# A change to a kernel

A Trainium2 kernel in raw Bass. Each change is traced through the code before it is run; then its result is given, and at the end why.

## The inputs

From the reference program:

~~~python
D_MODEL = 1024
BATCH = 1
SEQ = 256
DEPTH = 2
CTX_LEN = 256
GRID_W = 64
N_MIXERS = 4
Q_BLOCK = 128
ROPE_THETA = 10000.0
NORM_EPS = 1e-6
N_MOD = 9
D_FF = 2816
NEG_INF = -1e30
DA_QK_DIM = 64
DA_HEADS = D_MODEL // (2 * DA_QK_DIM)
DA_V_DIM = 2 * DA_QK_DIM
DA_QKV = 2 * DA_HEADS * 2 * DA_QK_DIM + DA_HEADS * DA_V_DIM
GA_HEAD_DIM = 128
GA_HEADS = D_MODEL // GA_HEAD_DIM
GA_KV_HEADS = 2
MLA_HEADS = 16
MLA_Q_RANK = 256
MLA_KV_RANK = 128
MLA_NOPE_DIM = 64
MLA_ROPE_DIM = 32
MLA_V_DIM = 64
SWA_HEAD_DIM = 64
SWA_HEADS = D_MODEL // SWA_HEAD_DIM
SWA_KV_HEADS = 2
WINDOW = 128
BAND = Q_BLOCK + 2 * WINDOW
DEPTH_2 = 1
HEAD_DIM = 64
DSA_GROUPS = ((128, 1), (512, 4), (2048, 16))
DSA_HEADS_PER_GROUP = 4
DSA_HEADS = DSA_HEADS_PER_GROUP * len(DSA_GROUPS)
MOBA_HEADS = 8
MOBA_BLOCK = 256
MOBA_TOPK = 3
MOBA_Q_CHUNK = 64
D_FF_2 = ((8 * D_MODEL // 3 + 127) // 128) * 128
DSA_WIDTH = DSA_HEADS * HEAD_DIM
MOBA_WIDTH = MOBA_HEADS * HEAD_DIM
EPS = 1e-6
NEG = -1e30
def setup_inputs(seed=0):
    out = dict(first_inputs(seed))
    for name, value in second_inputs(seed + 1).items():
        if name != "x":
            out[name + "_2"] = value
    return out
def setup_inputs(seed=0):
    import zlib
    import numpy as np
    out = dict(_drawn_inputs(seed))
    spreads = {}
    factors = {'da_subln': 4.321,
     'ga_q_norm': 8.0,
     'ga_k_norm': 8.0,
     'norm_ffn1_2': 8.0,
     'norm_mix_2': 8.0,
     'norm_ffn2_2': 23.447,
     'norm_final_2': 8.123}
    for name, (base, spread) in spreads.items():
        noise = np.random.default_rng([zlib.crc32(name.encode()), seed]).standard_normal(out[name].shape)
        drawn = base * np.exp(spread * noise) if base else spread * noise
        out[name] = __import__('jax').numpy.asarray(drawn.astype(out[name].dtype))
    for name, factor in factors.items():
        out[name] = (out[name] * factor).astype(out[name].dtype)
    return out
~~~

## The kernel

This version passes the check below. Parts that the changes do not touch are left out, as marked.

~~~python
import numpy as np
import concourse.bass as bass
import concourse.mybir as mybir
D = 1024
CH = D // 128
CTX, SEQ = 256, 256
TOK = CTX + SEQ
FULL, LAT = slice(0, TOK), slice(CTX, TOK)
DFF = 2816
FCH = DFF // 128
EPS = 1e-6
MASKED = -1e30
GRID_W = 64
THETA = 10000.0
RING = 4
TW = 1024
DA_HEADS, DA_QK = 8, 64
GA_HEADS, GA_KV, GA_DIM = 8, 2, 128
# ... lines 19 to 22 left out
MODS = 9 * CH
ADA_SLOTS = 4
# ... lines 25 to 27 left out
ADA_FREE = 4
# ... lines 29 to 39 left out
def sub_blocks():
# ... lines 41 to 49 left out
    assert at == 2 * MODS
    body_tiles = {"ffn": 2 * FCH, "da": 3 * DA_HEADS, "ga": 2 * GA_KV + GA_HEADS, "b2": 30 + 3 * CH}
    out, t, f = [], 0, 0
    for n, (kind, tok_in, tok_out, layer, part) in enumerate(spec):
        b = {"n": n, "kind": kind, "tok": tok_in, "tok_out": tok_out, "layer": layer, "part": part,
             "t_body": t, "t_out": t + body_tiles[kind], "f": f, "ada": ada.get(n, (0, 0, 0))}
        b["out_tiles"] = 3 * CH if kind == "ffn" else CH
        t = b["t_out"] + b["out_tiles"]
        f += kind == "ffn"
        out.append(b)
# ... lines 60 to 65 stand in the diff
        nonlocal t, idx
        it = {"what": what, "s": s, "g": g, "tok": tok, "t": t, "idx": idx, "norm": False, "rope": False, **more}
        t, idx = t + 1, idx + 1
        return it
    if kind == "da":
        for h in range(DA_HEADS):
            items = [item("q", h, 0, FULL, rope=True, par=h % 2), item("k", h, 0, FULL, rope=True, par=h % 2),
                     item("v", h, 0, FULL, par=h % 2)]
            sets.append({"s": h, "items": items, "q": items[:1], "k": items[1:2], "v": items[2:],
                         "units": [{"qt": qt, "keys": keys, "ocol": qt * 128} for qt, keys in
# ... lines 76 to 87 left out
    else:
        for s in range(6):
            ng = 3 if s < 2 else 1
            items = [item(w, s, g, LAT, par=s % 2) for g in range(ng) for w in "qkv"]
            sets.append({"s": s, "items": items, "q": items[0::3], "k": items[1::3], "v": items[2::3],
                         "units": [{"qt": qt, "j": j, "keys": 128 * (qt + 1), "ocol": (2 * j + qt) * 128}
                                   for j in (0, 1) for qt in (1, 0)]})
    for st in sets:
        st["first_unit"] = U
        for u in st["units"]:
            u.update(U=U, set=st, tiles=u["keys"] // 128)
# ... lines 99 to 106 stand in the diff
            turns += 1
        if op == "rot":
            ropes += 1
            x["rope_n"] = ropes
        if op == "ss":
            norms += 1
# ... lines 113 to 118 stand in the diff
        u["turns"] = []
        for a in range(0, len(u["blocks"]), 4):
            u["turns"].append(turns)
            add("T", (u, a, min(a + 4, len(u["blocks"]))))
        u["turn"] = turns - 1
    def add_part(part):
        nonlocal clock
        add("proj", part)
        clock += 1
        it, _, k1 = part
        if k1 == CH:
            if it["norm"] or it["rope"] or it["what"] == "v":
                pending.append(("ss" if it["norm"] else "rot" if it["rope"] else "vtr", it, clock + 2))
    def prepare(n):
        op, it, _ = pending.pop(n)
# ... lines 134 to 137 left out
        for n, (_, _, due) in enumerate(pending):
# ... lines 139 to 141 left out
    def prepare_all(of):
        while True:
            n = next((n for n, (_, it, _) in enumerate(pending) if any(it is o for o in of)), None)
            if n is None:
                return
            prepare(n)
    def parts(s):
        return [(it, k, k + 2) for it in sets[s]["items"] for k in range(0, CH, 2)] if s < len(sets) else []
    ahead = 2 if kind == "ga" else 1
    for s in range(ahead):
        ps = parts(s)
        if s == 0:
            ps[:CH] = [ps[n // 2 + n % 2 * (CH // 2)] for n in range(CH)]
        for part in ps:
# ... lines 156 to 163 stand in the diff
        if u:
# ... lines 165 to 170 stand in the diff
        if 1 <= U <= len(units):
# ... lines 172 to 177 stand in the diff
                prepare_all(st["q"] + st["k"])
# ... lines 179 to 184 stand in the diff
                prepare_all(old["set"]["v"])
            add("PV", old)
            if old["U"] == old["set"]["last_unit"]:
                if old["set"]["s"]:
                    prepare_all(sets[old["set"]["s"] - 1:old["set"]["s"]])
# ... lines 190 to 199 stand in the diff
    F32, F32R = mybir.dt.float32, mybir.dt.float32r
    ACT, ALU, AX = mybir.ActivationFunctionType, mybir.AluOpType, mybir.AxisListType
    BLOCKS, N_TILES = sub_blocks()
    EXP_SET, SILU_SET, SIG_SET = "natural_log_exp_and_others", "silu_and_others", "sigmoid_and_others"
    base = (nc.sbuf_base + 63) // 64 * 64
    H0 = base
# ... lines 206 to 208 left out
    MISC0 = RING0 + 3 * RING * TW * 4
# ... lines 210 to 216 left out
    take, _ = region(H0)
    h = take("h", [CH, TOK])
    take, _ = region(U0)
    u_hi, u_lo = take("u_hi", [CH, TOK], F32R), take("u_lo", [CH, TOK], F32R)
    take, _ = region(U0)
    y = take("y", [CH, TOK])
    take, _ = region(U0)
    final = take("final", [CH, SEQ])
    take, _ = region(GU0)
    gu_hi, gu_lo = take("gu_hi", [FCH, TOK], F32R), take("gu_lo", [FCH, TOK], F32R)
    take, _ = region(U0)
    ada_first = take("ada_first", [ADA_FIRST, D])
    lam_t = take("lam_t", [2, DA_QK])
    take, _ = region(GU0 + FCH * TOK * 4)
    ada_prod = take("ada_prod", [6, D])
    take, _ = region(GU0 + (FCH - ADA_FREE) * TOK * 4)
    ada_hi = take("ada_hi", [2, D])
    take, _ = region(GU0 + (2 * FCH - ADA_FREE) * TOK * 4)
    ada_lo = take("ada_lo", [2, D])
    take, _ = region(U0 + CH * TOK * 4)
    ada_out = take("ada_out", [ADA_SLOTS, D])
    take, _ = region(GU0)
# ... lines 239 to 249 left out
    o_hi, o_lo = take("o_hi", [CH, TOK], F32R), take("o_lo", [CH, TOK], F32R)
# ... lines 251 to 259 left out
    take, _ = region(MIX0 - (2 * SEQ + 2 * 768 + 2 * 768 + 2048) * 4)
    sig_a, sig_b, mg = take("sig_a", [2, SEQ]), take("sig_b", [2, SEQ]), take("mg", [2, SEQ])
    take, _ = region(RING0)
# ... lines 263 to 272 left out
    sq = take("sq", [2, TOK])
# ... lines 274 to 279 left out
    psum = nc.alloc_psum_tensor("psum", [128, 8, 512], F32)
    PVB, SSY, SSH = 2, 6, 7
    TURN = (3, 7)
# ... lines 283 to 288 left out
    hi_ready, lo_ready, tile_used = sem("hi_ready"), sem("lo_ready"), sem("tile_used")
# ... lines 290 to 294 left out
    h_ready, hsq_ready, hsq_used = sem("h_ready"), sem("hsq_ready"), sem("hsq_used")
# ... lines 296 to 299 left out
    y_evac, ysq_ready, yacc_ready, yss_ready = sem("y_evac"), sem("ysq_ready"), sem("yacc_ready"), sem("yss_ready")
    sqsum_zero, ymul_ready, ymul_pool = sem("sqsum_zero"), sem("ymul_ready"), sem("ymul_pool")
    out_ready, out_done = sem("out_ready"), sem("out_done")
    MS = {}
    for kind in ("da", "ga", "b2"):
        MS[kind] = {name: sem(f"{kind}_{name}") for name in (
# ... lines 306 to 308 left out
    sig_ready, gate_part, gate_sum, mhi_ready, merged_ready = (sem("sig_ready"), sem("gate_part"), sem("gate_sum"),
                                                               sem("mhi_ready"), sem("merged_ready"))
    LO0, USED0, PAIR0, ADA0 = RING, RING, 2, 2
# ... lines 312 to 314 left out
        both = [(slice(0, CTX), 2 * b["layer"] + 1), (LAT, 2 * b["layer"])]
# ... lines 316 to 329 left out
    plans = {b["kind"]: mixer_plan(b["kind"], b["t_body"]) for b in BLOCKS if b["kind"] != "ffn"}
# ... lines 331 to 336 left out
    def latents(it):
        n = width(it["tok"])
        off = it.get("place", it["g"]) * SEQ + n - SEQ
        return (q_st if it["what"] == "q" else k_st)[:, it["par"], off:off + SEQ]
    def v_tile(it, kt):
        off = it["g"] * SEQ + kt * 128
        return v_st[:, it["par"], off:off + 128]
    def scores_of(kind, u):
        b0 = 4 + 2 * (u["U"] % 2)
        if kind == "da":
# ... lines 347 to 352 stand in the diff
        return S[f"turn_free{turn % 2}"], turn // 2 + 1
    def slope_col(kind, u, g):
        s = u["set"]["s"]
        n = DSA_HPG * g + 2 * s + u["j"] if s < 2 else len(DSA_GROUPS) * DSA_HPG + 2 * (s - 2) + u["j"]
        c = COL["slopes"] + n
        return col[:, c:c + 1]
    def lag_of(kind):
        return 1 if kind == "da" else 2
    def exps_through(kind, U):
        return (2 if kind == "da" else 1) * (U + 1)
# ... lines 363 to 365 left out
    def _(sp):
# ... lines 367 to 369 left out
        for s, count in enumerate(ADA_GROUPS):
            sp.dma_start(ada_first[:, at:at + count, :],
                         A["ada_w"][at:at + count].rearrange("n p c -> p n c")).then_inc(ada_landed[s], 16)
# ... lines 373 to 376 left out
        def load_ada(phase, n, slot, i=0, per=0):
            sp.wait_ge(m_done, i * per + (n - ADA_SLOTS + 1))
            src = A["ada_w"][bass.ds(i * per + n, 1)].rearrange("o p c -> p (o c)")
            sp.dma_start(ada_tile(phase, slot), src).then_inc(ada_landed[slot], 16)
        def load(src, t, slot, cols):
            sp.wait_ge(lo_ready, t + 1)
            sp.dma_start(w_raw[:, slot, 0:cols], src).then_inc(raw_landed[slot], 16)
        def load_whole(dram, t0, count, ada=None):
            loops = count // RING
            first = 0
            if ada:
                n0, first, _ = ada
                for x in range(RING):
                    load(dram[x], t0 + x, (t0 + x) % RING, TW)
                sp.wait_ge(tile_used, t0 + USED0)
# ... lines 392 to 418 left out
                            sp.wait_ge(tile_used, b["t_out"] + USED0)
# ... lines 420 to 424 left out
                sp.wait_ge(tile_used, b["t_body"] + USED0)
# ... lines 426 to 477 left out
                pool.tensor_tensor(u_lo[:, c, b["tok"]], full, u_hi[:, c, b["tok"]].bitcast(F32), ALU.subtract)\
# ... lines 479 to 484 left out
                rests(b["t_out"], b["t_out"] + b["out_tiles"], out_cols)
            else:
                rests(t, b["t_out"] + b["out_tiles"])
            if b["n"] + 1 < len(BLOCKS):
                t = b["t_out"] + b["out_tiles"]
# ... lines 490 to 494 left out
    def _(act):
        logs = [0]
        scalar = nc.scalar
        def head(t, slot, cols=TW, i=0, per=0):
# ... lines 499 to 505 left out
        def rstd_of(out, ss, scale, ready, freed=None):
# ... lines 507 to 521 left out
        def pre_norm(b):
# ... lines 523 to 526 left out
            for c in range(CH):
                if n:
                    act.wait_ge(h_ready, CH * (n - 1) + c + 1)
                if c >= 2:
                    act.wait_ge(hsq_used, CH * n + c - 1)
                scalar.activation(sq[:, c % 2, tok], h[:, c, tok], ACT.Square).then_inc(hsq_ready, 1)
            act.wait_ge(hsq_used, CH * n + CH)
            rstd_of(rstd[:, tok], psum[:, SSH, tok], 1.0 / D, rstd_h_ready)
        def modulate(b):
            n, tok = b["n"], b["tok"]
            for c in range(CH):
                act.wait_ge(v1_ready, CH * n + c + 1)
                if b["layer"] is None:
                    last = scalar.activation(u_hi[:, c, tok], v1[:, c % 4, tok], ACT.Copy)
                else:
                    if c % 2 and c >= 5:
                        act.wait_ge(u_ready[1], CH // 2 * n + c // 2 - 1)
                    for part, m in conds(b):
                        last = scalar.activation(u_hi[:, c, part], v1[:, c % 4, part], ACT.Identity, bias=shift_of(b, m, c))
                        if c % 2:
                            last = scalar.activation(ufull[:, c // 2 % 2, part], v1[:, c % 4, part], ACT.Identity,
                                                     bias=shift_of(b, m, c))
                last.then_inc(uhi_ready, 1)
        def ffn_body(b):
            tok, f, t0 = b["tok"], b["f"], b["t_body"]
            scalar.preload_act_table_set(SILU_SET)
            with act.Fori(0, FCH // 2) as i:
                for j in range(2):
                    gate, up = t0 + 2 * j, t0 + 2 * j + 1
# ... lines 556 to 562 left out
        def output(b):
            n, tok = b["n"], b["tok_out"]
            gated = b["layer"] is not None
            parts = out_parts(b["kind"])
            per = 4 * len(parts)
            def chunks(i, end):
                for j in range(4):
                    for p in range(len(parts)):
                        t = b["t_out"] + len(parts) * j + p
# ... lines 572 to 578 stand in the diff
                chunks(0, False)
                chunks(1, True)
            else:
                with act.Fori(0, 2) as i:
                    chunks(i, False)
            if gated:
                act.wait_ge(yss_ready, n + 1)
                rstd_of(rstd[:, tok], psum[:, SSY, tok], 1.0 / D, rstd_y_ready)
        def mixer(b):
            kind = b["kind"]
            S = MS[kind]
            order, _ = plans[kind]
            scale = {"da": DA_QK ** -0.5, "ga": GA_DIM ** -0.5, "b2": 1.0}[kind]
            normed, last_oss = 0, None
            ss_turn = {}
            for op, x, turn in order:
                if op == "proj":
                    x, _, k1 = x
# ... lines 597 to 601 left out
                    if x["norm"]:
# ... lines 603 to 606 left out
                        scalar.activation(n_sq[:, x["idx"] % 2, x["tok"]], src, ACT.Square).then_inc(S["proj_evac"], 1)
                    else:
                        s = HEAD64 ** -0.5 if kind == "b2" and x["what"] == "q" else 1.0
                        scalar.activation(dst, src, ACT.Copy, scale=s).then_inc(S["proj_evac"], 1)
                    refill(x["t"])
                elif op == "ss":
                    act.wait_ge(S["turn_ready"], turn + 1)
                    if normed:
                        act.wait_ge(S["normed"], normed)
# ... lines 616 to 636 left out
                elif op == "O":
                    act.wait_ge(S["pv_ready"], x["last_unit"] + 1)
                    s = x["s"]
                    if kind == "da":
# ... lines 641 to 643 left out
                        scalar.activation(o_sq[:, :], psum[:, PVB, :], ACT.Square).then_inc(S["osq_ready"], 1)
                    elif kind == "ga":
                        scalar.activation(o_hi[:, s, LAT], psum[:, pv_bank(kind, s), LAT], ACT.Copy).then_inc(S["ohi_ready"], 1)
                    else:
                        for j in range(2):
                            p = slice(64 * j, 64 * j + 64)
                            last = scalar.activation(y_hi[p, s, :], psum[p, PVB, 256 * j:256 * j + 256], ACT.Copy)
                        last.then_inc(S["ohi_ready"], 1)
                elif op == "oss":
                    act.wait_ge(S["turn_ready"], turn + 1)
                    rstd_of(rs[:, :], psum[:, TURN[turn % 2], :], 1.0 / 128, S["rs_ready"], turn_freed(S, turn))
                    act.wait_ge(S["on_ready"], x["s"] + 1)
                    scalar.activation(o_hi[:, x["s"], :], o_raw[:, :], ACT.Copy).then_inc(S["ohi_ready"], 1)
        def gates(b):
            scalar.preload_act_table_set(SIG_SET)
            t0 = b["t_body"] + 30
            with act.Fori(0, 2) as i:
# ... lines 661 to 667 stand in the diff
                    refill(t0 + 3 * j + 2, i, 12)
            scalar.preload_act_table_set(EXP_SET)
        for b in BLOCKS:
            pre_norm(b)
            if b["n"] == 0:
                for k, (n, c) in enumerate(FIRST_PRODUCTS):
# ... lines 674 to 676 left out
                for t in range(RING):
# ... lines 678 to 688 left out
    def _(dve):
        vec = nc.vector
# ... lines 691 to 704 left out
        vec.tensor_scalar(neg_lam, small[:, 6:7], -LAMBDA_INIT, None, ALU.add).then_inc(lam_ready, 1)
        def dot(tile, c, q, junk, out, i=0, per=0):
            dve.wait_ge(ada_dot, i * per + (q - 1 + ADA0))
# ... lines 708 to 721 left out
        def ada_tile_in(n, slot, i=0, steps=0):
            dve.wait_ge(ada_landed[slot], i * (16 * steps) + 16 * (2 + (n - ADA_FIRST) // ADA_SLOTS))
        n_coefs = [0]
        def ada_finish(n0, n1):
            dve.wait_ge(m_done, n1)
            for layer in range(2):
                for part in range(3):
                    scale, gate = (MODS * layer + (3 * part + w) * CH for w in (1, 2))
# ... lines 730 to 764 left out
        def modulate(b):
# ... lines 766 to 769 left out
            def rest(c):
                dve.wait_ge(uhi_ready, CH * n + c + 1)
                if b["layer"] is None:
                    last = vec.tensor_tensor(u_lo[:, c, tok], v1[:, c % 4, tok], u_hi[:, c, tok].bitcast(F32), ALU.subtract)
                else:
                    for part, m in conds(b):
                        last = vec.scalar_tensor_tensor(out=u_lo[:, c, part], in0=v1[:, c % 4, part], scalar=shift_of(b, m, c),
                                                        in1=u_hi[:, c, part].bitcast(F32), op0=ALU.add, op1=ALU.subtract)
                last.then_inc(u_ready[0], 1)
            for c in range(CH):
                if c >= 4:
                    dve.wait_ge(u_ready[c % 2], CH // 2 * n + c // 2 - 1)
                for part, m in conds(b):
                    last = vec.scalar_tensor_tensor(out=v1[:, c % 4, part], in0=h[:, c, part], scalar=norm_gain(b, m, c),
                                                    in1=rstd[:, part], op0=ALU.mult, op1=ALU.mult)
                last.then_inc(v1_ready, 1)
# ... lines 786 to 788 left out
        def ffn_body(b):
            tok, f = b["tok"], b["f"]
            n0, first, _ = b["ada"]
            def steps(i, skip):
                for j in range(2):
# ... lines 794 to 799 left out
                    t0 = b["t_body"] + 4 * skip
                    dve.wait_ge(silu_ready, i * 2 + (m0 + 1))
                    dve.wait_ge(tile_used, i * 4 + (t0 + 2 * j + 2 + USED0))
                    vec.tensor_tensor(s_up[:, j, tok], s_up[:, j, tok], psum[:, 2 * j + 1, tok], ALU.mult)\
                       .then_inc(g_ready, 1)
                    dve.wait_ge(g_ready, i * 2 + (m0 + 1 + PAIR0))
# ... lines 806 to 810 left out
            if first:
                with dve.Fori(0, first) as i:
                    steps(i, 0)
                ada_finish(n0, n0 + 4 * first)
            with dve.Fori(0, FCH // 2 - first) as i:
                steps(i, first)
        def output(b):
            n, tok = b["n"], b["tok_out"]
            parts = len(out_parts(b["kind"]))
            if b["layer"] is None:
                weight = 1.0 if b["part"] == 1 else 0.5
                with dve.Fori(0, 2) as i:
# ... lines 823 to 829 stand in the diff
            dve.wait_ge(sqsum_zero, n + 1)
            n1 = b["ada"][0] + 4 * b["ada"][1]
            with dve.Fori(0, 2) as i:
                for j in range(4):
                    if b["ada"][2]:
                        for x in range(2):
                            m, slot = n1 + 2 * j + x, (2 * j + x) % ADA_SLOTS
                            ada_tile_in(m, slot, i, 2)
                            ada(ada_tile("output", slot), m, 0, i, 8)
                    dve.wait_ge(tile_used, i * (4 * parts) + (b["t_out"] + parts * (j + 1) + USED0))
                    dve.wait_ge(ysq_ready, i * 4 + (CH * n + j + 1 + PAIR0))
                    dve.wait_ge(yacc_ready, i * 4 + (CH * n + j + PAIR0))
                    vec.tensor_tensor(sqsum[:, tok], sqsum[:, tok], sq[:, j % 2, tok], ALU.add).then_inc(yacc_ready, 1)
# ... lines 843 to 849 stand in the diff
            dve.wait_ge(rstd_y_ready, n + 1)
            own = [c for c in range(CH) if c not in POOL_MUL]
            def add(c):
                if c in POOL_MUL:
                    dve.wait_ge(ymul_pool, len(POOL_MUL) * n + POOL_MUL.index(c) + 1)
                else:
                    dve.wait_ge(ymul_ready, len(own) * n + own.index(c) + 1)
                vec.tensor_tensor(h[:, c, tok], h[:, c, tok], y[:, c, tok], ALU.add).then_inc(h_ready, 1)
            dve.wait_ge(y_evac, CH * n + CH + PAIR0)
            added = 0
            for c in own:
                vec.tensor_tensor(y[:, c, tok], y[:, c, tok], rstd[:, tok], ALU.mult).then_inc(ymul_ready, 1)
# ... lines 862 to 869 left out
        def mixer(b):
            kind = b["kind"]
            S = MS[kind]
            order, _ = plans[kind]
# ... lines 874 to 878 left out
            def combine(u):
# ... lines 880 to 888 left out
                if kind != "da":
                    vec.tensor_scalar(out, prob[:, U % 2, 0:n], stat[:, U % 4, 6:7], None, ALU.mult).then_inc(S["pc_ready"], 1)
# ... lines 891 to 902 left out
            for op, x, turn in order:
# ... lines 904 to 907 left out
                    vec.scalar_tensor_tensor(out=item_stage(x), in0=item_stage(x), scalar=gain, in1=rs[:, x["tok"]],
                                             op0=ALU.mult, op1=ALU.mult).then_inc(S["normed"], 1)
# ... lines 910 to 926 left out
                elif op == "S":
# ... lines 928 to 930 left out
                    if kind == "b2":
# ... lines 932 to 935 left out
                        for g in range(ng):
                            vec.scalar_tensor_tensor(out=sbias[:, U % 2, g * n:g * n + n], in0=dist[:, d0 + g * n:d0 + g * n + n],
                                                     scalar=slope_col(kind, x, g), in1=scores_of(kind, x)[:, g * n:g * n + n],
                                                     op0=ALU.mult, op1=ALU.add).then_inc(S["biased"], 1)
# ... lines 940 to 949 left out
                elif op == "T":
                    u, _, _ = x
                    t_turn[u["U"]] = u["turn"]
                elif op == "O":
                    dve.wait_ge(S["pv_ready"], x["last_unit"] + 1)
                    s = x["s"]
                    if kind == "da":
                        dve.wait_ge(S["osq_ready"], s + 1)
                        if s:
                            dve.wait_ge(S["olo_ready"], s)
                        vec.tensor_scalar(o_raw[:, :], psum[:, PVB, :], col[:, COL["subln"]:COL["subln"] + 1],
                                          1.0 - LAMBDA_INIT, ALU.mult, ALU.mult).then_inc(S["o_evac"], 1)
                        continue
                    dve.wait_ge(S["ohi_ready"], s + 1)
                    if kind == "ga":
                        vec.tensor_tensor(o_lo[:, s, LAT], psum[:, pv_bank(kind, s), LAT], o_hi[:, s, LAT].bitcast(F32), ALU.subtract)\
                           .then_inc(S["olo_ready"], 1)
                    else:
                        for j in range(2):
                            p = slice(64 * j, 64 * j + 64)
                            last = vec.tensor_tensor(y_lo[p, s, :], psum[p, PVB, 256 * j:256 * j + 256],
                                                     y_hi[p, s, :].bitcast(F32), ALU.subtract)
                        last.then_inc(S["olo_ready"], 1)
                elif op == "oss":
                    s = x["s"]
                    dve.wait_ge(S["rs_ready"], s + 1)
                    dve.wait_ge(S["o_evac"], s + 1)
                    vec.tensor_tensor(o_raw[:, :], o_raw[:, :], rs[:, :], ALU.mult).then_inc(S["on_ready"], 1)
                    dve.wait_ge(S["ohi_ready"], s + 1)
                    vec.tensor_tensor(o_lo[:, s, :], o_raw[:, :], o_hi[:, s, :].bitcast(F32), ALU.subtract)\
                       .then_inc(S["olo_ready"], 1)
        def gates(b):
# ... lines 982 to 988 stand in the diff
                    vec.tensor_tensor(sig_b[:, j % 2, :], sig_b[:, j % 2, :], psum[:, bank + 3, 0:SEQ], ALU.mult)\
                       .then_inc(gate_part, 1)
                    dve.wait_ge(gate_part, i * 4 + (j + 1))
                    vec.tensor_tensor(mg[:, j % 2, :], sig_a[:, j % 2, :], sig_b[:, j % 2, :], ALU.add).then_inc(gate_sum, 1)
                    dve.wait_ge(gate_sum, i * 4 + (j + 1))
                    hi = mg_hi[:, bass.ds(i * 4 + j, 1), :].rearrange("p o t -> p (o t)")
# ... lines 995 to 997 left out
                    vec.tensor_tensor(lo, mg[:, j % 2, :], hi.bitcast(F32), ALU.subtract).then_inc(merged_ready, 1)
# ... lines 999 to 1008 left out
        for c in range(CH):
            g = COL["norm2"] + 3 * CH + c
            vec.scalar_tensor_tensor(out=final[:, c, :], in0=h[:, c, LAT], scalar=col[:, g:g + 1], in1=rstd[:, LAT],
                                     op0=ALU.mult, op1=ALU.mult).then_inc(out_ready, 1)
    @block.tensor
    def _(pe):
        mm = nc.tensor.matmul
        pe.wait_ge(set_up, 2)
        def blocks(slot, out, moving, ks, first=0, start=True, stop=True, ready=None, rest_ready=None):
            for n, k in enumerate(ks):
                if ready is not None:
                    ready(k)
                w = slice((first + n) * 128, (first + n + 1) * 128)
                x_hi, x_lo = moving(k)
                mm(out, w_hi[:, slot, w], x_hi, start=start and n == 0, stop=False)
                mm(out, w_lo[:, slot, w], x_hi, start=False, stop=False)
                if rest_ready is not None:
                    rest_ready(k)
                last = mm(out, w_hi[:, slot, w], x_lo, start=False, stop=stop and n == len(ks) - 1)
            return last
        def split(t, i=0, per=0):
            pe.wait_ge(lo_ready, i * per + (t + 1 + LO0))
            return t % RING
        def pre_norm(b):
            n, tok = b["n"], b["tok"]
            for c in range(CH):
                pe.wait_ge(hsq_ready, CH * n + c + 1)
                mm(psum[:, SSH, tok], ones[:, :], sq[:, c % 2, tok], start=c == 0, stop=c == CH - 1).then_inc(hsq_used, 1)
        def normed(tok):
            return lambda k: (u_hi[:, k, tok], u_lo[:, k, tok])
# ... lines 1039 to 1041 left out
        def u_chunk(b):
            return {"ready": lambda k: pe.wait_ge(uhi_ready, CH * b["n"] + k + 1),
                    "rest_ready": lambda k: pe.wait_ge(u_ready[k % 2], CH // 2 * b["n"] + k // 2 + 1)}
        def ffn_body(b):
            tok, t0 = b["tok"], b["t_body"]
            def step(m, j, i=0):
                pe.wait_ge(g_ready, i * 2 + (FCH * b["f"] + m + 1))
                for n in range(2):
                    t = t0 + 2 * m + n
                    blocks(split(t, i, 4), psum[:, 2 * j + n, tok], normed(tok), range(CH)).then_inc(tile_used, 1)
            pe.wait_ge(g_ready, FCH * b["f"] + 1)
            slots = split(t0), split(t0 + 1)
            for k in range(CH):
                for n in range(2):
                    last = blocks(slots[n], psum[:, n, tok], normed(tok), [k], first=k, start=k == 0, stop=k == CH - 1,
                                  **u_chunk(b))
                    if k == CH - 1:
                        last.then_inc(tile_used, 1)
            step(1, 1)
            with pe.Fori(0, FCH // 2 - 1) as i:
                for j in range(2):
                    step(2 + j, j, i)
        def output(b):
            n, tok = b["n"], b["tok_out"]
            parts = out_parts(b["kind"])
            if b["kind"] == "ffn":
# ... lines 1068 to 1096 stand in the diff
            def item_ready(it):
                if it["rope"]:
                    pe.wait_ge(S["qk_ready"], it["rope_n"])
                else:
                    pe.wait_ge(S["proj_evac"], it["idx"] + 1)
            def turn_wait(turn):
                if turn >= 2:
                    pe.wait_ge(*turn_freed(S, turn - 2))
            for op, x, turn in order:
                if op == "proj":
                    x, k0, k1 = x
                    if x["idx"] >= 2 and not k0:
                        pe.wait_ge(S["proj_evac"], x["idx"] - 1)
                    slot = x["t"] % RING if k0 else split(x["t"])
                    last = blocks(slot, psum[:, x["idx"] % 2, x["tok"]], normed(x["tok"]), range(k0, k1), first=k0,
                                  start=k0 == 0, stop=k1 == CH, **(u_chunk(b) if x["idx"] == 0 else {}))
                    if k1 == CH:
                        last.then_inc(tile_used, 1)
                elif op == "ss":
                    pe.wait_ge(S["proj_evac"], x["idx"] + 1)
# ... lines 1117 to 1119 left out
                elif op == "rot":
                    if x["norm"]:
                        pe.wait_ge(S["normed"], x["norm_n"])
                    else:
                        pe.wait_ge(S["proj_evac"], x["idx"] + 1)
                    turn_wait(turn)
                    mm(psum[:, TURN[turn % 2], 0:SEQ], rot, latents(x), start=True, stop=True).then_inc(S["turn_ready"], 1)
                elif op == "vtr":
                    pe.wait_ge(S["proj_evac"], x["idx"] + 1)
                    turn_wait(turn)
                    src = item_stage(x)
                    for kt in range(width(x["tok"]) // 128):
                        last = nc.tensor.transpose(psum[:, TURN[turn % 2], kt * 128:(kt + 1) * 128],
                                                   src[:, kt * 128:(kt + 1) * 128], ident)
                    last.then_inc(S["turn_ready"], 1)
                elif op == "S":
# ... lines 1136 to 1147 left out
                    if kind == "ga":
                        q = latents(st["q"][0])[:, x["qt"] * 128 - CTX:x["qt"] * 128 - CTX + 128]
                        last = mm(out, q, k_st[:, st["k"][0]["par"], 0:n], start=True, stop=True)
                    elif kind == "da":
                        for m in range(2):
                            rows = slice(64 * m, 64 * m + 64)
                            q = q_st[rows, st["q"][0]["par"], x["qt"] * 128:x["qt"] * 128 + 128]
                            last = mm(out[:, m, :], q, k_st[rows, st["k"][0]["par"], 0:n], start=True, stop=True)
                    else:
                        rows = slice(64 * x["j"], 64 * x["j"] + 64)
                        for g in range(len(st["v"])):
                            q0 = g * SEQ + x["qt"] * 128
                            last = mm(out[:, g * n:g * n + n], q_st[rows, st["q"][g]["par"], q0:q0 + 128],
                                      k_st[rows, st["k"][g]["par"], g * SEQ:g * SEQ + n], start=True, stop=True)
                    last.then_inc(S["s_ready"], 1)
                elif op == "T":
# ... lines 1164 to 1166 left out
                    for n in range(a, e):
                        last = nc.tensor.transpose(psum[:, TURN[turn % 2], (n - a) * 128:(n - a + 1) * 128],
                                                   pcomb[:, u["U"] % 2, n * 128:(n + 1) * 128], ident)
                    last.then_inc(S["turn_ready"], 1)
                elif op == "PV":
                    st, U = x["set"], x["U"]
                    done = x["turns"] + [it["turn"] for it in st["v"]]
                    for bank in range(2):
                        if any(n % 2 == bank for n in done):
                            pe.wait_ge(*turn_freed(S, max(n for n in done if n % 2 == bank)))
                    if U == st["first_unit"] and st["s"]:
                        if kind == "ga":
                            if st["s"] > 1:
                                pe.wait_ge(S["olo_ready"], st["s"] - 1)
                        elif kind == "da":
                            pe.wait_ge(S["o_evac"], st["s"])
                            pe.wait_ge(S["osq_ready"], st["s"])
                        else:
                            pe.wait_ge(S["olo_ready"], st["s"])
                    for n, (g, kt) in enumerate(x["blocks"]):
# ... lines 1187 to 1211 stand in the diff
                keep_clock(b["tok"], 2)
            if b["kind"] == "ffn":
                ffn_body(b)
            else:
                mixer(b)
                if b["kind"] == "b2":
                    gates(b)
            output(b)
            if b["layer"] is not None:
                keep_clock(b["tok_out"], 2)
# ... lines 1222 to 1228 left out
def _tables():
# ... lines 1230 to 1250 left out
    parts = []
# ... lines 1252 to 1260 left out
def kernel(**inputs):
    import concourse.bacc as bacc
    from concourse.bass_utils import run_bass_kernel_spmd
    I = {k: np.asarray(v) for k, v in inputs.items()}
# ... lines 1265 to 1283 left out
    ga = _tiles(I["ga_w_in"][0])
    per = GA_HEADS // GA_KV
# ... lines 1286 to 1303 left out
~~~

## The check

Each version is built for the chip and then run in the instruction-level simulator with its race detector on. The run must end, and the outputs must be finite and agree with the reference within bounds. A version can fail by a data race, a semaphore race, a deadlock, NaN or inf, wrong values, a read of memory that it has not written, or a refusal by the build. The simulator fills memory that was never written with NaN and refuses most reads of bytes that still belong to an earlier tile.

## Change 1, to the kernel above

~~~diff
--- before.py
+++ after.py
@@ -60,6 +60,8 @@
     return out, t
 def out_parts(kind):
     return [(0, 8), (8, 15), (15, 22)] if kind == "ffn" else [(0, 8)]
+FILL_UNITS = 3
+FILL_KEPT = {"da": 4, "ga": 2, "b2": 0}
 def mixer_plan(kind, t0):
     sets, t, idx, U = [], t0, 0, 0
     def item(what, s, g, tok, **more):
@@ -99,8 +101,9 @@
             U += 1
         st["last_unit"] = U - 1
     order, turns, ropes, norms, clock, pending = [], 0, 0, 0, 0, []
+    heads = done = 0
     def add(op, x):
-        nonlocal turns, ropes, norms
+        nonlocal turns, ropes, norms, heads
         entry = [op, x, None]
         if op in ("ss", "rot", "vtr", "T", "oss"):
             entry[2] = turns
@@ -113,6 +116,8 @@
             x["norm_n"] = norms
         if op in ("ss", "vtr", "oss"):
             x["turn"] = entry[2]
+        if op == "oss":
+            heads += 1
         order.append(entry)
     def add_T(u):
         u["blocks"] = [(g, kt) for g in range(len(u["set"]["v"])) for kt in range(u["tiles"])]
@@ -156,8 +161,21 @@
             add_part(part)
             prepare_due()
     units = [u for st in sets for u in st["units"]]
+    if kind == "b2":
+        filler = [(n, k, k + 2, 0) for n in range(2) for k in range(0, CH, 2)]
+    else:
+        last = sets[-1]["s"]
+        filler = [(d, k, min(k + 2, last), min(k + 2, last)) for k in range(0, last, 2) for d in range(2)]
+    kept = FILL_KEPT[kind]
+    def fill(count):
+        nonlocal clock
+        while count and len(filler) > kept and filler[0][3] <= done:
+            add("early", filler.pop(0)[:3])
+            clock += 1
+            count -= 1
     LAG = 2
     for U in range(len(units) + LAG):
+        done = heads
         u = units[U] if U < len(units) else None
         old = units[U - LAG] if U >= LAG else None
         mine = []
@@ -165,6 +183,7 @@
             st = u["set"]
             nxt, n, nu = parts(st["s"] + ahead), U - st["first_unit"], len(st["units"])
             mine = nxt[n * len(nxt) // nu:(n + 1) * len(nxt) // nu]
+        fills = 1 if not mine and U >= len(units) - FILL_UNITS else 0
         third = -(-len(mine) // 3)
         if old:
             add_T(old)
@@ -172,6 +191,7 @@
             add("C", units[U - 1])
         for part in mine[:third]:
             add_part(part)
+        fill(fills)
         prepare_due()
         if u:
             if U == st["first_unit"]:
@@ -179,6 +199,7 @@
             add("S", u)
         for part in mine[third:2 * third]:
             add_part(part)
+        fill(fills)
         prepare_due()
         if old:
             if old["U"] == old["set"]["first_unit"]:
@@ -190,10 +211,18 @@
                 add("O", old["set"])
                 if kind == "da":
                     pending.append(("oss", old["set"], clock + 2))
+                else:
+                    heads += 1
         for part in mine[2 * third:]:
             add_part(part)
             prepare_due()
+        fill(fills)
         prepare_due()
+    done = len(sets)
+    fill(len(filler))
+    prepare_all([it for _, it, _ in pending])
+    kept = 0
+    fill(len(filler))
     prepare_all([it for _, it, _ in pending])
     return order, idx
 def build(nc, A):
@@ -347,6 +376,10 @@
             return psum[:, 4:6, 0:u["keys"]]
         n = u["keys"] * len(u["set"]["v"])
         return psum[:, b0:b0 + 2, :].rearrange("p a b -> p (a b)")[:, 0:n]
+    def out_bank(b, j):
+        if b["kind"] in ("da", "ga"):
+            return (0, 1, 4, 5)[j % 4]
+        return (4 if b["kind"] == "ffn" else 0) + j % 2
     def pv_bank(kind, s):
         return 5 if kind == "ga" and s % 2 else PVB
     def turn_freed(S, turn):
@@ -572,7 +605,7 @@
                         tile_done(t, i, per)
                         if gated and p == len(parts) - 1:
                             act.wait_ge(yacc_ready, i * 4 + (CH * n + j + 1))
-                            scalar.activation(sq[:, j % 2, tok], psum[:, 4 + j % 2, tok], ACT.Square)\
+                            scalar.activation(sq[:, j % 2, tok], psum[:, out_bank(b, j), tok], ACT.Square)\
                                   .then_inc(ysq_ready, 1)
                         refill(t, i, per, last=end and t + per + RING >= N_TILES)
             if b["t_out"] + b["out_tiles"] == N_TILES:
@@ -661,7 +694,7 @@
                 for j in range(4):
                     for n, sig in ((0, sig_a), (1, sig_b)):
                         tile_done(t0 + 3 * j + n, i, 12)
-                        scalar.activation(sig[:, j % 2, :], psum[:, 4 * (1 - j % 2) + n, 0:SEQ], ACT.Sigmoid)\
+                        scalar.activation(sig[:, j % 2, :], psum[:, 4 * (j % 2) + n, 0:SEQ], ACT.Sigmoid)\
                               .then_inc(sig_ready, 1)
                         refill(t0 + 3 * j + n, i, 12)
                     tile_done(t0 + 3 * j + 2, i, 12)
@@ -823,7 +856,7 @@
                     for j in range(4):
                         dve.wait_ge(tile_used, i * (4 * parts) + (b["t_out"] + parts * (j + 1) + USED0))
                         hc = h[:, bass.ds(i * 4 + j, 1), tok].rearrange("p o t -> p (o t)")
-                        vec.scalar_tensor_tensor(out=hc, in0=psum[:, 4 + j % 2, tok], scalar=weight, in1=hc,
+                        vec.scalar_tensor_tensor(out=hc, in0=psum[:, out_bank(b, j), tok], scalar=weight, in1=hc,
                                                  op0=ALU.mult, op1=ALU.add).then_inc(h_ready, 1)
                 return
             vec.memset(sqsum[:, tok], 0.0).then_inc(sqsum_zero, 1)
@@ -843,7 +876,7 @@
                     for part, m in conds({**b, "tok": tok}):
                         gate = g_col[:, 3 * m + b["part"], bass.ds(i * 4 + j, 1)]
                         yc = y[:, bass.ds(i * 4 + j, 1), part].rearrange("p o t -> p (o t)")
-                        last = vec.tensor_scalar(yc, psum[:, 4 + j % 2, part], gate, None, ALU.mult)
+                        last = vec.tensor_scalar(yc, psum[:, out_bank(b, j), part], gate, None, ALU.mult)
                     last.then_inc(y_evac, 1)
             if b["ada"][2]:
                 ada_finish(n1, n1 + 8 * b["ada"][2])
@@ -982,7 +1015,7 @@
             t0 = b["t_body"] + 30
             with dve.Fori(0, 2) as i:
                 for j in range(4):
-                    bank = 4 * (1 - j % 2)
+                    bank = 4 * (j % 2)
                     dve.wait_ge(sig_ready, i * 8 + (2 * j + 2))
                     dve.wait_ge(tile_used, i * 12 + (t0 + 3 * j + 3 + USED0))
                     vec.tensor_tensor(sig_a[:, j % 2, :], sig_a[:, j % 2, :], psum[:, bank + 2, 0:SEQ], ALU.mult)
@@ -1068,29 +1101,43 @@
                 ready = lambda k: pe.wait_ge(gu_ready, FCH * b["f"] + k + 1 + PAIR0)
                 moving = lambda k: (gu_hi[:, k, tok], gu_lo[:, k, tok])
             elif b["kind"] == "b2":
-                ready = lambda k: pe.wait_ge(merged_ready, k + 1 + PAIR0)
+                ready = lambda k: pe.wait_ge(merged_ready, max(k, CH - 2) + 1 + PAIR0)
                 moving = lambda k: (mg_hi[:, k, :], mg_lo[:, k, :])
             else:
                 ready = lambda k: pe.wait_ge(MS[b["kind"]]["olo_ready"], k + 1)
                 moving = lambda k: (o_hi[:, k, tok], o_lo[:, k, tok])
-            with pe.Fori(0, 2) as i:
-                for j in range(4):
-                    if b["layer"] is None:
-                        pe.wait_ge(h_ready, i * 4 + (CH * n + j - 1))
-                    else:
-                        pe.wait_ge(y_evac, i * 4 + (CH * n + j + 1))
-                        pe.wait_ge(ysq_ready, i * 4 + (CH * n + j + 1))
-                    for p, (k0, k1) in enumerate(parts):
-                        t = b["t_out"] + len(parts) * j + p
-                        blocks(split(t, i, 4 * len(parts)), psum[:, 4 + j % 2, tok], moving, range(k0, k1),
-                               start=p == 0, stop=p == len(parts) - 1, ready=None if j else ready).then_inc(tile_used, 1)
+            def chunk(j, i=0, per=0, early=False):
+                if early:
+                    t = b["t_out"] + j
+                    blocks(t % RING, psum[:, out_bank(b, j), tok], moving, [CH - 1], first=CH - 1, start=False,
+                           ready=ready).then_inc(tile_used, 1)
+                    return
+                if b["layer"] is None:
+                    pe.wait_ge(h_ready, i * per + (CH * n + j - 1))
+                else:
+                    before = CH * n + j + 1 - (2 if b["kind"] != "ffn" else 0)
+                    pe.wait_ge(y_evac, i * per + before)
+                    pe.wait_ge(ysq_ready, i * per + before)
+                for p, (k0, k1) in enumerate(parts):
+                    t = b["t_out"] + len(parts) * j + p
+                    blocks(split(t, i, per * len(parts)), psum[:, out_bank(b, j), tok], moving, range(k0, k1),
+                           start=p == 0, stop=p == len(parts) - 1, ready=None if j else ready).then_inc(tile_used, 1)
+            if b["kind"] in ("da", "ga"):
+                for j in range(2):
+                    chunk(j, early=True)
+                for j in range(2, CH):
+                    chunk(j)
+            else:
+                with pe.Fori(0, 2) as i:
+                    for j in range(4):
+                        chunk(j, i, 4)
             if b["layer"] is not None:
                 pe.wait_ge(yacc_ready, CH * n + CH + PAIR0)
                 mm(psum[:, SSY, tok], ones[:, :], sqsum[:, tok], start=True, stop=True).then_inc(yss_ready, 1)
         def mixer(b):
             kind = b["kind"]
             S = MS[kind]
-            order, _ = plans[kind]
+            order, n_items = plans[kind]
             biased = 0
             pe.wait_ge(tables_in, 16)
             freed = {}
@@ -1187,25 +1234,45 @@
                         last = mm(psum[:, pv_bank(kind, st["s"]), x["ocol"]:x["ocol"] + 128], v_tile(st["v"][g], kt),
                                   probT[:, U % 2, n * 128:(n + 1) * 128], start=n == 0, stop=n == len(x["blocks"]) - 1)
                     last.then_inc(S["pv_ready"], 1)
+                elif op == "early":
+                    d, k0, k1 = x
+                    if d + k0 == 0:
+                        pe.wait_ge(S["proj_evac"], n_items)
+                    if kind == "b2":
+                        t = b["t_body"] + 30 + d
+                        last = blocks(t % RING if k0 else split(t), psum[:, d, 0:SEQ], normed(LAT), range(k0, k1), first=k0,
+                                      start=k0 == 0, stop=k1 == CH)
+                        if k1 == CH:
+                            last.then_inc(tile_used, 1)
+                    else:
+                        t = b["t_out"] + d
+                        pe.wait_ge(S["olo_ready"], k1)
+                        tok = b["tok_out"]
+                        blocks(t % RING if k0 else split(t), psum[:, out_bank(b, d), tok],
+                               lambda k: (o_hi[:, k, tok], o_lo[:, k, tok]), range(k0, k1), first=k0, start=k0 == 0, stop=False)
                 elif op == "oss":
                     pe.wait_ge(S["osq_ready"], x["s"] + 1)
                     turn_wait(turn)
                     mm(psum[:, TURN[turn % 2], :], ones[:, :], o_sq[:, :], start=True, stop=True).then_inc(S["turn_ready"], 1)
         def gates(b):
             t0 = b["t_body"] + 30
-            heads = lambda k: pe.wait_ge(MS["b2"]["olo_ready"], k + 1)
             branch = lambda k: (y_hi[:, k, :], y_lo[:, k, :])
-            with pe.Fori(0, 2) as i:
-                for j in range(4):
-                    bank = 4 * (1 - j % 2)
+            def chunk(j, i=0, early=False):
+                bank = 4 * (j % 2)
+                if not early:
                     pe.wait_ge(merged_ready, i * 4 + (j + 1))
                     for n in range(2):
                         t = t0 + 3 * j + n
                         blocks(split(t, i, 12), psum[:, bank + n, 0:SEQ], normed(LAT), range(CH)).then_inc(tile_used, 1)
-                    slot = split(t0 + 3 * j + 2, i, 12)
-                    ready = None if j else heads
-                    blocks(slot, psum[:, bank + 2, 0:SEQ], branch, range(0, 2), ready=ready)
-                    blocks(slot, psum[:, bank + 3, 0:SEQ], branch, range(2, 6), first=2, ready=ready).then_inc(tile_used, 1)
+                slot = split(t0 + 3 * j + 2, i, 12)
+                if early:
+                    pe.wait_ge(MS["b2"]["olo_ready"], 6)
+                blocks(slot, psum[:, bank + 2, 0:SEQ], branch, range(0, 2))
+                blocks(slot, psum[:, bank + 3, 0:SEQ], branch, range(2, 6), first=2).then_inc(tile_used, 1)
+            for j in range(4):
+                chunk(j, early=j == 0)
+            for j in range(4):
+                chunk(4 + j)
         for b in BLOCKS:
             pre_norm(b)
             if b["n"]:
~~~

### Trace

1. Hunks in order.
- Plan: `FILL_UNITS`, `FILL_KEPT`, counters `heads` and `done`, list `filler`, closure `fill`, new op `"early"`. Clock ticks from fills move pending ops earlier. The tail drains in two stages.
- `out_bank`: da/ga output in banks 0,1,4,5; b2 in 0,1; ffn in 4,5. The ACT square, both DVE evacuations and the PE use it.
- Gates: bank base becomes `4 * (j % 2)` in ACT, DVE and PE.
- PE output: `chunk`, with waits lowered by 2 for da/ga and `merged_ready` raised to `max(k, CH - 2)`.
- PE mixer: `"early"` body with waits on `proj_evac` and `olo_ready`. PE gates are unrolled, with chunk 0 partly early.

2. Filler contents. For da/ga, `last` = 7, assuming eight sets (the ga set lines are left out; `o_hi[:, s, LAT]` with CH = 8 fits). The list is (0,0,2),(1,0,2),(0,2,4),(1,2,4),(0,4,6),(1,4,6),(0,6,7),(1,6,7). Are any k missing? Output `chunk(j, early=True)` adds `[CH - 1]` with `first=CH - 1, start=False` and default stop. That is 0..7 once each, start only at k=0 and stop only at k=7. For b2, n=0 runs k=0..6 by two, then n=1, each with its own start and stop. Complete.

3. Does the drain empty the list? After the loop `done = len(sets)`, so thresholds up to 7 pass, and `fill(len(filler))` stops at `kept`. The last oss is then prepared, `kept = 0` is seen through the closure, and the rest is emitted. For b2, kept is 0. `add` touches x only under named ops, so a tuple is harmless there. The printed ACT and DVE branches compare op names; some of those lines are left out.

4. Banks 0 and 1 against projections, which use `x["idx"] % 2`. Fill runs only when `mine` is empty near the end, so every projection part already precedes it in the order. The first early op has d + k0 = 0 and waits `proj_evac >= n_items`; the plan returns `idx`, 30 for b2. Both banks are evacuated, and program order on the PE covers d=1. Other mixer banks are scores 4..6, PV 2 (5 for odd ga heads) and turns 3,7. None is 0 or 1, so neither a start flag clearing its bank nor a collision reaches them.

5. Ring slots. Early d=0 calls `split(t_out)` at k0=0 and d=1 `split(t_out+1)`; later parts use `t % RING`. The slots stay held because `tile_used` for t_out rises only in `chunk(0, early=True)`, then t_out+1, then t_out+2 from `chunk(2)`. The count stays monotone and in tile order. In b2, tiles +30 and +31 increment early at k1 = CH, and the gates continue at +32. ACT refills those slots only after `tile_done` in its own gates phase. The heads of t_out and t_out+1 come from `refill(x["t"])` on projection tiles four earlier, already before this point. No cycle is formed.

6. Can an early wait on `olo_ready` deadlock? k1 <= `done`, sampled at the start of the iteration. For ga, heads rise when `O` is added; for da, when `oss` is. The producing ACT and DVE ops therefore precede the early op in the order, and the PE matmuls they need do too. Middle case, da (1,2,4): four oss ops already emitted, wait 4. Last: (1,6,7) waits 7 after oss 7 was emitted. The final k=7 uses `ready`, `olo_ready >= 8`. It resolves.

7. Output waits, da/ga. y_evac carries the PAIR0 = 2 credit. Chunk j waits CH*n + j - 1, so j-3 evacuations of this block are done, chunks 0..j-4. Chunk 4 (bank 0) needs chunk 0: wait CH*n+3, one real evacuation. Chunk 7 (bank 5) needs chunk 3: four. The same holds for ysq. Chunk 2 opens bank 4 and chunk 3 bank 5, where scores or odd ga PV lived; `olo_ready >= 8` in chunk 0 follows the last evacuation. ACT and DVE loops use j in 0..3 with i adding 4, and `[j % 4]` agrees with PE's 4..7.

8. Gate chunks. J=0 uses banks 0..3. Bank 2 held PV; `olo_ready >= 6` comes after DVE's subtraction, itself after ACT's `ohi_ready`. Bank 3 is a turn bank: each PV waits `turn_freed` for its turns, so the last PV implies it free. J=1 uses banks 4..7, whose last scores and turns are read before that PV. J=2 waits `merged_ready >= 3`, one real merge, freeing banks 0..3. J=7 waits 8, six real, chunk 5. `chunk(4 + j)` gives absolute tiles t0+12.. and the right parity.

9. Sigmoid outputs lie below MIX0, perhaps over mixer buffers. Tile +30 can now complete before the last T and PV. Could ACT write sig_a too soon? ACT reaches `gates` only after its own `O` of the last set, which waits `pv_ready` for the last unit; that PV follows every transpose and the combines behind them. The order survives.

10. b2 output in bank 0 or 1. Gate chunk 6 was the last user of banks 0..3. The first `ready(0)` waits 6+1+2 = 9, seven real merges, so chunk 6 is consumed before the first matmul. At k=7 it waits 10. Chunks from j=2 wait `h_ready` CH*n+j-1, the evacuation of j-2. This takes the layer-None branch, so the `- 2` term plays no part.

11. The next block. ffn body writes banks 0..3 after `u_chunk`, which hangs on h, and h is added only after `y_evac, CH * n + CH + PAIR0`. `keep_clock` after output has its body left out. If it wrote bank 0 or 1, chunks 4 and 5 would be ordered only through yacc and DVE order.

12. Clock effects. Fills can bring vtr, ss, rot or oss forward. Turn numbers are assigned at `add` and read by all engines from one order, and `turn_wait` covers bank reuse. Reuse of o_sq is bounded by `prepare_all(sets[s-1:s])` before `O`. Evacuation positions of T lie partly in left-out lines.

13. Operands: out is PSUM fp32, the moving operands are the same o_hi/o_lo and u tiles, at most 512 columns in one bank. Legal.

14. Weighing: no printed line yields a fault. The riskiest new access is the early write to banks 0/1 in the mixer's tail, closed by `pe.wait_ge(S["proj_evac"], n_items)`. Next comes b2 output in bank 0, closed by `max(k, CH - 2) + 1 + PAIR0`. Residual risk is `keep_clock` and the shifted turns. The forecast is a pass.

Verdict before the run: it passes the check (chance of passing: 77 in 100).

### Result

The version passed the check.

## Why change 1 passed

A near version failed with a data race:

~~~text
PsumBankConflict: PSUM bank conflict (core 0): PE WRITE(psum) and the earlier Activation READ(psum) both use PSUM bank 4, partitions 0-31, and nothing orders them: the earlier instruction is Activation instruction #1200 and engine PE is only synchronized with Activation instructions through #1199.
Prior Instruction I-4978 : ACT Activation wait:S[tile_used]>=R[Activation_tmp_4975] out=[dt.float32@sig_a_85_set+256:[[512, 128], [1, 256]]] in=[dt.float32@psum_set+2048:[[4096, 128], [1, 256]], 0, 1, 0] func=ActivationFunctionType.Sigmoid  update:S[sig_ready]++1
[cut]
~~~

From that version to this one (the hunks that bear on the fault; 5 others are left out):

~~~diff
--- before.py
+++ after.py
@@ -375,5 +378,7 @@
         return psum[:, b0:b0 + 2, :].rearrange("p a b -> p (a b)")[:, 0:n]
     def out_bank(b, j):
-        return (0 if b["kind"] in ("da", "ga") else 4) + j % 2
+        if b["kind"] in ("da", "ga"):
+            return (0, 1, 4, 5)[j % 4]
+        return (4 if b["kind"] == "ffn" else 0) + j % 2
     def pv_bank(kind, s):
         return 5 if kind == "ga" and s % 2 else PVB
@@ -1097,5 +1102,5 @@
                 moving = lambda k: (gu_hi[:, k, tok], gu_lo[:, k, tok])
             elif b["kind"] == "b2":
-                ready = lambda k: pe.wait_ge(merged_ready, k + 1 + PAIR0)
+                ready = lambda k: pe.wait_ge(merged_ready, max(k, CH - 2) + 1 + PAIR0)
                 moving = lambda k: (mg_hi[:, k, :], mg_lo[:, k, :])
             else:
~~~

The easiest break is the hand-over from b2's gates to its output. Gates now use `bank = 4 * (j % 2)`, so gate chunk 7 fills banks 4 to 7 and chunk 6 banks 0 to 3. The near version's `out_bank` gave b2 banks 4 and 5, and its `ready` for k=0 waited `merged_ready` 3, one real merge. PE's own gate chunk 7 waits 8, six real merges. Neither covers the chunk-7 sigmoids.

The message matches. The ACT read at `psum_set+2048` is bank 4, and `sig_a` at +256 is an odd j. PE was synchronized through #1199, one short of that Sigmoid, #1200. The message gives no chunk, but the wait of PE's gate chunk 7 already covers the odd chunks through 5, which leaves chunk 7.

Here `out_bank` returns `0 + j % 2` for b2, banks last used by chunk 6. `max(k, CH - 2) + 1 + PAIR0` makes the first wait 9, seven real merges, so chunk 6 is consumed.

In the earlier kernel chunk 7 sat in banks 0 to 3 and output in 4 and 5. Chunk 6's sigmoids there were likely ordered through the ring: tile t_out needs the slot of the last chunk-6 tile (`refill` body left out).

The deciding rule is in the message. The PSUM page agrees: two engines on one bank and quadrant must be ordered.

On a chip. No chip run of this version is shown, and a pass in the simulator leaves that open.

The trace in hindsight. The forecast was right. Step 10 decides it: wait 9 less PAIR0 is seven merges, hence chunk 6. It does not say that banks 4 and 5 would have met chunk 7.

Step 6 is false in "k1 <= `done`, sampled at the start of the iteration". After the loop `done = len(sets)`, 8, so the test is vacuous there. For da, `kept` 4 stops the fills after the four parts with thresholds 2 and 4, and `prepare_all` emits the pending oss before the rest.

Steps 5 and 12 lean on left-out lines (`refill`, the T evacuations), step 2 on assumed ga sets. Step 11's `keep_clock` doubt and step 12's shifted turns are settled for the simulator only. No second fault was named.

To carry over. When a change flips the bank parity of one phase, list the banks of its last two chunks beside the first banks of the next phase. Subtract the semaphore's starting credit from each wait to see which chunk's readers it really covers.
